# A change to a kernel

A Trainium2 kernel in raw Bass. Each change is traced through the code before it is run; then its result is given, and at the end why.

## The inputs

From the reference program:

~~~python
D_MODEL = 1024
BATCH = 1
SEQ = 512
DEPTH = 1
LRU_WIDTH = 512
LRU_BLOCKS = 8
LRU_BLOCK_DIM = LRU_WIDTH // LRU_BLOCKS
LRU_CONV = 4
LRU_C = 8.0
N_HEADS = 8
HEAD_DIM = 64
ATT_WIDTH = N_HEADS * HEAD_DIM
MIX_WIDTH = LRU_WIDTH + ATT_WIDTH
IN_WIDTH = 2 * LRU_WIDTH + 3 * ATT_WIDTH
MOBA_BLOCK = 256
MOBA_TOPK = 3
Q_CHUNK = 32
D_FF = 3072
FFN_CONV = 3
PLE_DIM = 256
EPS = 1e-6
NEG = -1e30
kernel_name = "hymba_rglru_moba_convffn_ple"
_drawn_inputs = setup_inputs
def setup_inputs(seed: int = 0) -> dict:
    key = jax.random.key(seed)
    ks = jax.random.split(key, 24)
    f32 = jnp.float32
    def nrm(k, shape, scale):
        return jax.random.normal(k, shape, f32) * scale
    def gain(k, shape):
        return 1.0 + 0.05 * jax.random.normal(k, shape, f32)
    u = jax.random.uniform(ks[9], (DEPTH, LRU_WIDTH), f32, 0.9, 0.999)
    a0 = u ** (1.0 / LRU_C)
    lru_lambda = jnp.log(a0) - jnp.log1p(-a0)
    return {
        "x": nrm(ks[0], (BATCH, SEQ, D_MODEL), 1.0),
        "p": nrm(ks[1], (DEPTH, BATCH, SEQ, PLE_DIM), 1.0),
        "ln_mix": gain(ks[2], (DEPTH, D_MODEL)),
        "w_in": nrm(ks[3], (DEPTH, D_MODEL, IN_WIDTH), D_MODEL ** -0.5),
        "conv_w": nrm(ks[4], (DEPTH, LRU_CONV, LRU_WIDTH), LRU_CONV ** -0.5),
        "conv_b": nrm(ks[5], (DEPTH, LRU_WIDTH), 0.01),
        "gate_a_w": nrm(ks[6], (DEPTH, LRU_BLOCKS, LRU_BLOCK_DIM, LRU_BLOCK_DIM), LRU_BLOCK_DIM ** -0.5),
        "gate_a_b": nrm(ks[7], (DEPTH, LRU_WIDTH), 0.01),
        "gate_x_w": nrm(ks[8], (DEPTH, LRU_BLOCKS, LRU_BLOCK_DIM, LRU_BLOCK_DIM), LRU_BLOCK_DIM ** -0.5),
        "gate_x_b": nrm(ks[10], (DEPTH, LRU_WIDTH), 0.01),
        "lru_lambda": lru_lambda,
        "q_gain": gain(ks[11], (DEPTH, HEAD_DIM)),
        "k_gain": gain(ks[12], (DEPTH, HEAD_DIM)),
        "w_out": nrm(ks[13], (DEPTH, MIX_WIDTH, D_MODEL), MIX_WIDTH ** -0.5),
        "ln_ffn": gain(ks[14], (DEPTH, D_MODEL)),
        "w_up": nrm(ks[15], (DEPTH, D_MODEL, 2 * D_FF), D_MODEL ** -0.5),
        "ffn_conv_w": nrm(ks[16], (DEPTH, FFN_CONV, D_FF), FFN_CONV ** -0.5),
        "ffn_conv_b": nrm(ks[17], (DEPTH, D_FF), 0.01),
        "w_down": nrm(ks[18], (DEPTH, D_FF, D_MODEL), D_FF ** -0.5),
        "ln_ple": gain(ks[19], (DEPTH, D_MODEL)),
        "w_ple_gate": nrm(ks[20], (DEPTH, D_MODEL, D_MODEL), D_MODEL ** -0.5),
        "w_ple_proj": nrm(ks[21], (DEPTH, PLE_DIM, D_MODEL), PLE_DIM ** -0.5),
    }
def setup_inputs(seed=0):
    import zlib
    import numpy as np
    out = dict(_drawn_inputs(seed))
    spreads = {}
    factors = {'gate_a_b': 64.0,
     'gate_x_b': 60.922,
     'q_gain': 6.474,
     'k_gain': 7.162,
     'ffn_conv_b': 8.0,
     'ln_ple': 7.356,
     'conv_b': 2.798}
    for name, (base, spread) in spreads.items():
        noise = np.random.default_rng([zlib.crc32(name.encode()), seed]).standard_normal(out[name].shape)
        drawn = base * np.exp(spread * noise) if base else spread * noise
        out[name] = __import__('jax').numpy.asarray(drawn.astype(out[name].dtype))
    for name, factor in factors.items():
        out[name] = (out[name] * factor).astype(out[name].dtype)
    return out
~~~

## The kernel

This version passes the check below. Parts that the changes do not touch are left out, as marked.

~~~python
from contextlib import ExitStack
import concourse.bass as bass
from concourse import mybir
F32 = mybir.dt.float32
F32R = mybir.dt.float32r
I32 = mybir.dt.int32
ALU = mybir.AluOpType
ACT = mybir.ActivationFunctionType
AX = mybir.AxisListType
P = 128
T = 512
TT = T // P
D = 1024
KD = D // P
# ... lines 15 to 17 left out
DH = 64
PAIRS = HEADS // 2
FF = 3072
FT = FF // P
# ... lines 22 to 24 left out
RING = 4
CW = 1024
KB = 1024
# ... lines 28 to 33 left out
C_OA = C_OL + 4
C_UP = C_OA + 4
PHASES = 3
PH_CHUNKS = 2 * FT // PHASES
PH_PAIRS = FT // PHASES // 2
C_PP = C_UP + PHASES * PH_CHUNKS
C_PG = C_PP + 1
C_PQ = C_PG + KD
# ... lines 42 to 55 left out
    for half, tiles in enumerate(halves):
# ... lines 57 to 65 left out
PV_BANK = 7
TEND = 0
FILL_BANK = [2, 3, 7, 3, 3, 3, 3, 3]
OA_BANK = [3, 4, 5, 6, 0, 1, 2, 7]
S_OFF = {3: 0, 2: 512, 0: 896, 1: 1024}
PT_OFF = {0: 0, 1: 512, 3: 896, 2: 1024}
# ... lines 72 to 76 left out
PRODUCTS = ((T3, W00, None, None), (T4, W11, None, None), (T1, W00, W11, ALU.add), (B22, W10, W00, ALU.add),
            (T7, W10, W11, ALU.subtract), (B11, W01, W11, ALU.add), (T6, W01, W00, ALU.subtract))
GIVES = (((1, 1), (3, 1)), ((0, -1), (2, -1)), ((0, 1), (3, 1)), ((1, 1), (0, -1)), ((0, 1),), ((2, 1), (3, -1)), ((3, 1),))
UNITS = [(0, 0), (1, 0), (2, 0), (0, 1), (1, 1), (2, 1)] + [(o, q) for o in range(3, 7) for q in range(2)]
N_UNITS = len(UNITS)
# ... lines 82 to 92 stand in the diff
    return c - (RING - 1)
def lows_upto(ph, u):
    return N_UNITS * ph + u + 1
def after_down(c):
    return (c - C_UP) // PH_CHUNKS if c >= C_UP + PH_CHUNKS and (c - C_UP) % PH_CHUNKS < RING and c < C_PP + RING else 0
def slope(h):
    return 2.0 ** (-8.0 * (h + 1) / HEADS)
def build(nc, x, x_t, p_t, lead_in, weights, vectors, gates, out):
    with ExitStack() as ctx:
        arena = 203 * KB
        base = [nc.sbuf_base + 31 & ~31]
        def at(name, shape, offset, dt=F32):
            return nc.alloc_sbuf_tensor_at(name, shape, dt, offset=base[0] + offset)
        def sem(name):
            return ctx.enter_context(nc.semaphore(name))
        raw = [at(f"raw{s}", [P, CW], 4 * KB * s) for s in range(RING)]
        whi = [at(f"whi{s}", [P, CW], 4 * KB * (4 + s), F32R) for s in range(RING)]
        wlo = [at(f"wlo{s}", [P, CW], 4 * KB * (8 + s), F32R) for s in range(RING)]
# ... lines 111 to 114 left out
        uhi = at("uhi", [P, KD, T], 64 * KB, F32R)
        ulo = at("ulo", [P, KD, T], 80 * KB, F32R)
# ... lines 117 to 135 left out
        gwlo = at("gwlo", [P, LT, P], BIG + 92 * KB, F32R)
        gwhi = at("gwhi", [P, LT, P], BIG + 56 * KB, F32R)
        xchi = at("xchi", [P, 2, T], BIG + 84 * KB, F32R)
# ... lines 139 to 146 stand in the diff
        back = at("back", [P, KD, T], 80 * KB)
        h3 = [at(f"h3_{m}", [P, T], BIG + off * KB) for m, off in enumerate((0, 4, 6, 10, 2, 8, 12, 14))]
        pp = at("pp", [P, KD - TT, T], BIG + 16 * KB)
# ... lines 150 to 188 left out
            return sum(len(parts(i)) for i in range(st))
        psum = ctx.enter_context(nc.psum_tensor("psum", [P, 8 * 512], F32))
        bank = [psum[:, 512 * i:512 * (i + 1)] for i in range(8)]
# ... lines 192 to 200 stand in the diff
            return mbank[4 * (f // 2 % 2) + 2 * (f % 2) + half]
        block_in = [sem(f"block_in{k}") for k in range(KD)]
        raw_in = [sem(f"raw_in{s}") for s in range(RING)]
        w_hi, w_lo = sem("w_hi"), sem("w_lo")
        chunk_done = sem("chunk_done")
# ... lines 206 to 238 left out
        g_out, f_tap, f_conv, f_gelu, v_out, f_prod, t_ok, act_hi, act_lo = (
            sem(n) for n in ("g_out", "f_tap", "f_conv", "f_gelu", "v_out", "f_prod", "t_ok", "act_hi", "act_lo"))
        y_copy = sem("y_copy")
        w_sum, d_hi, d_lo, d_step = (sem(n) for n in ("w_sum", "d_hi", "d_lo", "d_step"))
        unit_done, res_moved = sem("unit_done"), sem("res_moved")
        turned, h_ok = sem("turned"), sem("h_ok")
        p_hi, p_lo, pp_done, pp_ok = (sem(n) for n in ("p_hi", "p_lo", "pp_done", "pp_ok"))
# ... lines 246 to 249 left out
        def _(sp):
            def load(c, s):
# ... lines 252 to 259 left out
                sp.dma_start(raw[s][:, :], weights[bass.ds(c * P, P), :]).then_inc(raw_in[s], 16)
# ... lines 261 to 326 left out
            def load_held(ph, block, q):
                if ph:
                    sp.wait_ge(w_sum, SUMS * (ph - 1) + ((9, 10), (7, 8))[block][q])
                    sp.wait_ge(d_lo, lows_upto(ph - 1, 4))
                r = down_row(ph, block, q)
                sp.dma_start(source(block, q)[:, :], weights[bass.ds(r * P, P), :]).then_inc(block_in[block], 16)
            def load_ring(ph, block, q):
                sp.wait_ge(w_lo, whole_count(C_UP + PH_CHUNKS * (ph + 1) - RING + 2 * (block - 2) + q))
# ... lines 335 to 350 left out
            sp.wait_ge(chunk_done, C_PP)
            sp.dma_start(back[:, :, :], out[:, :, :]).then_inc(res_moved, 16)
            for c in range(C_PP, N_CHUNKS):
                load(c, c % RING)
                if c == C_PP + 1:
                    sp.wait_ge(w_sum, SUMS * (PHASES - 1) + 8)
                    sp.wait_ge(d_lo, lows_upto(PHASES - 1, 4))
# ... lines 358 to 365 left out
        def _(pool):
# ... lines 367 to 374 left out
            pool.wait_ge(pool_step, 3)
            nc.gpsimd.affine_select(out=dist[:, :], in_=dist[:, :], compare_op=ALU.is_ge, fill=NEG, base=T - P,
# ... lines 377 to 384 stand in the diff
                w = slice(n * 2 * P if n else P, (n + 1) * 2 * P) if n < 2 else slice((k % 2) * LRU, (k % 2 + 1) * LRU)
                pool.wait_ge(half_hi, n + 1)
# ... lines 387 to 389 left out
                nc.gpsimd.tensor_tensor(wlo[k // 2][:, w], raw[k // 2][:, w] if n else lead[:, KD + P:KD + 2 * P],
                                        whi[k // 2][:, w].bitcast(F32), ALU.subtract).then_inc(half_lo, 1)
# ... lines 392 to 394 left out
            nc.gpsimd.tensor_tensor(gwlo[:, :, :], gw[:, :, :], gwhi[:, :, :].bitcast(F32), ALU.subtract).then_inc(gw_lo, 1)
# ... lines 396 to 398 left out
            def att_split(pair):
                pool.wait_ge(att_ok, 2 * pair + 2)
                pool.wait_ge(att_hi, pair + 1)
                nc.gpsimd.tensor_tensor(mixlo[:, LT + pair, :], tmp[:, 3, :], mixhi[:, LT + pair, :].bitcast(F32),
                                        ALU.subtract).then_inc(att_lo, 1)
            def both_parts(c, s):
                pool.wait_ge(raw_in[s], 16 * (c // RING))
                pool.wait_ge(chunk_done, c - (RING - 1))
                nc.gpsimd.tensor_copy(whi[s][:, :], raw[s][:, :]).then_inc(w_hi, 1)
# ... lines 408 to 416 left out
            pool.wait_ge(prob_ok, 14)
            both_parts(C_OA + 3, 3)
# ... lines 419 to 425 stand in the diff
                nc.gpsimd.tensor_tensor(low[:, CW // 2:CW], whole[:, CW // 2:CW], high[:, CW // 2:CW].bitcast(F32),
                                        ALU.subtract).then_inc(d_lo, 1)
            for ph in range(PHASES):
                for i in range(PH_CHUNKS):
                    c = C_UP + ph * PH_CHUNKS + i
                    lo_part(c, c % RING)
                for u in range(N_UNITS):
                    unit_low(ph, u)
            for c in range(C_PP, N_CHUNKS):
                lo_part(c, c % RING)
            left = slice(0, T // 2)
# ... lines 437 to 439 left out
        def _(act):
            def hi_part(c, s, use_done=True):
                act.wait_ge(raw_in[s], (c - s) * (16 // RING) if not isinstance(c, int) else 16 * (c // RING))
                if use_done:
# ... lines 444 to 450 stand in the diff
                    act.wait_ge(row_sq, j - 1)
                nc.scalar.activation(junk[0][:, :], xtok[:, j, :], ACT.Square, accum_out=ss1[:, j:j + 1]).then_inc(row_sq, 1)
            def norm_x(c):
                act.wait_ge(block_in[c], 16)
                nc.scalar.activation(uhi[:, c, :], res[:, c, :], ACT.Copy,
                                     scale=lead[:, c:c + 1]).then_inc(u_hi, 1)
            def hi_half(k):
                h = slice((k % 2) * LRU, (k % 2 + 1) * LRU)
                act.wait_ge(half_in[k - 1], 16)
                nc.scalar.activation(whi[k // 2][:, h], raw[k // 2][:, h], ACT.Copy).then_inc(half_hi, 1)
            act.wait_ge(ident_ok, 1)
            nc.scalar.activation(ones_r[:, :], ones[:, :], ACT.Copy).then_inc(ones_ok, 1)
# ... lines 463 to 481 left out
            for j in range(TT):
                nc.scalar.activation(diag_lo[:, j * P:(j + 1) * P], ident[:, :], ACT.Copy, scale=rstd_lo[:, j:j + 1]).then_inc(diag_ok, 1)
# ... lines 484 to 490 left out
            def keep_conv(m):
                act.wait_ge(conv_step, 3 * (m + 1))
                if m < 2:
                    nc.scalar.activation(xchi[:, m, :], bank[m][:, :], ACT.Copy).then_inc(xc_hi, 1)
                nc.scalar.activation(lx[:, m, :], bank[m][:, :], ACT.Copy).then_inc(lx_ok, 1)
            def hi_conv(m):
                act.wait_ge(lx_ok, m + 1)
                act.wait_ge(gates_done, 2)
                nc.scalar.activation(xchi[:, m % 2, :], lx[:, m, :], ACT.Copy).then_inc(xc_hi, 1)
# ... lines 500 to 504 left out
            nc.scalar.activation(gwhi[:, :, :], gw[:, :, :], ACT.Copy).then_inc(gw_hi, 1)
# ... lines 506 to 582 left out
            def top_scale(st):
                act.wait_ge(rinv_ok, st + 1)
                for n, (e, i, _, _) in enumerate(parts(st)):
                    if i >= TT - 2:
                        v = prob[(2 * (st // 2) + e) % 4][:, S_OFF[i]:S_OFF[i] + (i + 1) * P]
                        nc.scalar.activation(v, v, ACT.Copy, scale=sm[:, st % 2, 15 + n:16 + n]).then_inc(top_ok, 1)
            for n, j in enumerate(V_ORDER):
                if n < TT - 1:
                    act.wait_ge(v_rows, n + 1)
                else:
                    act.wait_ge(chunk_done, C_V + 4)
# ... lines 594 to 596 left out
            def move_values(h):
# ... lines 598 to 600 left out
                to, of = DH * (h % 2), DH * (1 - h % 2)
                nc.scalar.activation(tmp[to:to + DH, 2, :], bank[PV_BANK][of:of + DH, :], ACT.Copy).then_inc(pv_moved, 1)
            def hi_att(pair):
                act.wait_ge(att_ok, 2 * pair + 2)
                nc.scalar.activation(mixhi[:, LT + pair, :], tmp[:, 3, :], ACT.Copy).then_inc(att_hi, 1)
# ... lines 606 to 609 left out
            for h in range(HEADS):
                for part, (c0, b, w, _) in enumerate(TURNED):
# ... lines 612 to 614 left out
                    nc.scalar.activation(prThi[h % 2][:, c0:c0 + w], bank[b][:, 0:w], ACT.Copy).then_inc(prT_hi, 1)
# ... lines 616 to 635 left out
            for s in range(4):
                norm_hi(2 * s)
                norm_hi(2 * s + 1)
                hi_part(C_UP + s, s)
# ... lines 640 to 644 left out
            hi_part(C_UP + RING, 0)
            hi_part(C_UP + RING + 1, 1)
            hi_part(C_UP + RING + 2, 2)
            act.wait_ge(ms_ok, 2)
            nc.scalar.activation(rbc[:, :], rbc[:, :], ACT.Sqrt).then_inc(std_ok, 1)
# ... lines 650 to 656 stand in the diff
                act.wait_ge(f_conv, f * 2 + 2)
                nc.scalar.activation(ytile[f % 4], ytile[f % 4], ACT.Gelu_apprx_tanh,
                                     bias=vec[:, f + V_FCB:f + V_FCB + 1]).then_inc(f_gelu, 1)
            def act_pair(pair):
                act.wait_ge(f_prod, 2 * pair + 2)
                nc.scalar.activation(yquad[pair % 2][:, 3, :], up_bank(2 * pair + 1, 1)[:, HALF:T], ACT.Copy).then_inc(y_copy, 1)
                act.wait_ge(y_copy, pair + 1)
                if pair >= PH_PAIRS:
# ... lines 665 to 682 stand in the diff
                else:
                    n = SUM_UNITS.index(u)
                    whole = ws[SUM_AT[n]]
                    act.wait_ge(w_sum, SUMS * ph + n + 1)
                nc.scalar.activation(high[:, :], whole[:, :], ACT.Copy).then_inc(d_hi, 1)
            def norm_ple(m):
                act.wait_ge(h_ok, m + 1)
                nc.scalar.activation(uhi[:, m, :], h3[m][:, :], ACT.Copy,
                                     scale=vec[:, V_LN_PLE + m:V_LN_PLE + m + 1]).then_inc(u_hi, 1)
            def square_ple(m):
# ... lines 693 to 699 stand in the diff
                    act.wait_ge(pp_done, t + 1)
                else:
                    act.wait_ge(chunk_done, C_PP + 1)
                nc.scalar.activation(pp[:, t, :], gbank[t][:, :], ACT.Copy).then_inc(pp_ok, 1)
            for ph in range(PHASES):
                for p in range(PH_PAIRS):
                    pair = ph * PH_PAIRS + p
                    f, c = 2 * pair, up_chunk(2 * pair, 0)
# ... lines 708 to 733 stand in the diff
                        hi_part(C_UP + PH_CHUNKS * (ph + 1) + s, s)
            act.wait_ge(p_in, 16)
            act.wait_ge(w_sum, SUMS * PHASES)
            for k in range(2):
                nc.scalar.activation(pThi[:, k, :], ptok[:, k, :], ACT.Copy).then_inc(p_hi, 1)
            hi_part(C_PP, 0)
            hi_part(C_PP + 1, 1)
# ... lines 741 to 744 left out
            hi_part(C_PP + 2, 2)
            norm_ple(2)
            norm_ple(3)
            hi_part(C_PP + 3, 3)
# ... lines 749 to 773 left out
        def _(dve):
            V = nc.vector
            def split_u(m, n, gain):
                dve.wait_ge(u_hi, n + 1)
                V.scalar_tensor_tensor(ulo[:, m, :], res[:, m, :],
                                       lead[:, m:m + 1] if n < 2 else vec[:, m + gain:m + gain + 1], uhi[:, m, :].bitcast(F32),
                                       ALU.mult, ALU.subtract).then_inc(u_lo, 1)
            dve.wait_ge(block_in[0], 16)
            V.tensor_scalar(wg[:, :], lead[:, KD:KD + P], lead[:, 0:1], None, ALU.mult).then_inc(wg_ok, 1)
            V.tensor_copy(whi[0][:, P:2 * P], lead[:, KD + P:KD + 2 * P]).then_inc(half_hi, 1)
            dve.wait_ge(half_in[KD - 1], 16)
            V.tensor_copy(whi[0][:, 2 * P:LRU], raw[0][:, 2 * P:LRU]).then_inc(half_hi, 1)
# ... lines 786 to 1024 left out
            def split_sum(n):
# ... lines 1026 to 1028 left out
                V.tensor_tensor(acc_lo[:, :], acc[:, :], acc_hi[:, :].bitcast(F32), ALU.subtract).then_inc(acc_split, 1)
            split_sum(1)
            dve.wait_ge(sos_done, 1)
            V.tensor_scalar(rbc[:, :], mbank[7][:, :], 1.0 / D, EPS, ALU.mult, ALU.add).then_inc(ms_ok, 1)
# ... lines 1033 to 1035 left out
            def up_gate(f):
                dve.wait_ge(chunk_done, up_chunk(f, 0) + 1)
# ... lines 1038 to 1045 left out
            def up_value(f):
                dve.wait_ge(chunk_done, up_chunk(f, 1) + 1)
# ... lines 1048 to 1057 left out
            def pair_sums(pair):
# ... lines 1059 to 1061 left out
                if pair:
                    dve.wait_ge(act_lo, 2 * pair)
                V.tensor_tensor(ts[:, 0, :], quad[:, 0, :], even[:, HALF:T], ALU.add).then_inc(t_ok, 1)
                dve.wait_ge(y_copy, pair + 1)
                V.tensor_tensor(ts[:, 3, :], even[:, HALF:T], quad[:, 3, :], ALU.subtract).then_inc(t_ok, 1)
                V.tensor_tensor(ts[:, 1, :], odd[:, 0:HALF], quad[:, 3, :], ALU.add).then_inc(t_ok, 1)
                V.tensor_tensor(ts[:, 2, :], quad[:, 0, :], odd[:, 0:HALF], ALU.subtract).then_inc(t_ok, 1)
                V.tensor_tensor(ts[:, 4, :], quad[:, 0, :], odd[:, HALF:T], ALU.add).then_inc(t_ok, 1)
            def low_plain(pair):
                dve.wait_ge(act_hi, 2 * pair + 1)
                V.tensor_tensor(alo[:, pair % PH_PAIRS, 0:2, :], yquad[pair % 2][:, 0:4:3, :], ahi[:, pair % PH_PAIRS, 0:2, :].bitcast(F32),
                                ALU.subtract).then_inc(act_lo, 1)
            def low_sums(pair):
                dve.wait_ge(act_hi, 2 * pair + 2)
                dve.wait_ge(t_ok, 5 * (pair + 1))
                V.tensor_tensor(alo[:, pair % PH_PAIRS, 2:7, :], ts[:, :, :], ahi[:, pair % PH_PAIRS, 2:7, :].bitcast(F32),
                                ALU.subtract).then_inc(act_lo, 1)
            def weight_sum(ph, n):
# ... lines 1080 to 1091 stand in the diff
            written = {}
            given = [0]
            def give(ph, o):
                dve.wait_ge(unit_done, N_UNITS * ph + PRODUCT_UNITS[o])
                if ph == 0 and o == 0:
                    dve.wait_ge(res_moved, 16)
                    dve.wait_ge(sqr, KD)
                first = 2 * (o % 4)
                for idx, sign in GIVES[o]:
                    m, h = divmod(idx, 2)
                    for tiles in ([slice(0, 2)] if o % 4 != 2 else [slice(0, 1), slice(1, 2)]):
                        b = (3, 0, 2, 6)[o % 4] if tiles.start == 0 else 5
                        wide = tiles.stop - tiles.start
                        src = psum[:, 512 * b:512 * (b + wide)].rearrange("p (t w) -> p t w", w=T)
                        dst = tok[:, 2 * h + tiles.start:2 * h + tiles.stop, m * T:(m + 1) * T]
                        if ph == 0 and o < 2:
                            ins = V.tensor_scalar(dst, src, float(sign), None, ALU.mult)
                        else:
                            dve.wait_ge(d_step, written[idx])
                            ins = V.tensor_tensor(dst, dst, src, ALU.add if sign > 0 else ALU.subtract)
                        ins.then_inc(d_step, 1)
                        given[0] += 1
                    written[idx] = given[0]
# ... lines 1115 to 1119 left out
            def low_ple(m):
                dve.wait_ge(u_hi, 2 * KD + m + 1)
                V.scalar_tensor_tensor(ulo[:, m, :], h3[m][:, :], vec[:, V_LN_PLE + m:V_LN_PLE + m + 1],
                                       uhi[:, m, :].bitcast(F32), ALU.mult, ALU.subtract).then_inc(u_lo, 1)
# ... lines 1124 to 1128 left out
            for ph in range(PHASES):
                for p in range(PH_PAIRS):
                    pair = ph * PH_PAIRS + p
# ... lines 1132 to 1136 left out
                    up_value(f)
                    up_product(f)
                    if p >= 2:
# ... lines 1140 to 1152 stand in the diff
                    V.memset(acc[:, :], 0.0).then_inc(lru_step, 1)
                    dve.wait_ge(lru_step, n_step[0] + 1)
                weight_sum(ph, 6)
                give(ph, 0)
                weight_sum(ph, 7)
                give(ph, 1)
                weight_sum(ph, 8)
                weight_sum(ph, 9)
                give(ph, 2)
                give(ph, 3)
                give(ph, 4)
                if ph < PHASES - 1:
                    give(ph, 5)
                    give(ph, 6)
            for k in range(2):
                dve.wait_ge(p_hi, k + 1)
                V.tensor_tensor(pTlo[:, k, :], ptok[:, k, :], pThi[:, k, :].bitcast(F32), ALU.subtract).then_inc(p_lo, 1)
            add_back(0)
            add_back(1)
            give(PHASES - 1, 5)
            low_ple(0)
            low_ple(1)
# ... lines 1175 to 1182 stand in the diff
            add_back(6)
            low_ple(5)
            add_back(7)
# ... lines 1186 to 1191 left out
            V.tensor_scalar(rbc[:, :], gbank[7][:, :], 1.0 / D, EPS, ALU.mult, ALU.add).then_inc(ms_ok, 1)
# ... lines 1193 to 1195 left out
            def scale_gate(m, c):
                V.tensor_tensor(sg[:, m, c], gbank[m][:, c], rbc[:, c], ALU.mult).then_inc(gate_ok, 1)
# ... lines 1198 to 1203 left out
            for m in range(KD - 1):
                dve.wait_ge(chunk_done, C_PG + m + 1)
# ... lines 1206 to 1209 left out
            for m in range(TT, KD - 1):
                dve.wait_ge(pp_done, m)
                finish(m, m, whole, gbank[m - TT][:, :])
            halves = [slice(half * (T // 2), (half + 1) * (T // 2)) for half in range(2)]
            dve.wait_ge(chunk_done, C_PG + KD)
# ... lines 1215 to 1218 left out
            V.tensor_tensor(sg[:, KD - 1, halves[0]], sg[:, KD - 1, halves[0]], gbank[3][:, 0:T // 2], ALU.mult).then_inc(mul_ok, 1)
# ... lines 1220 to 1222 left out
        def _(pe):
# ... lines 1224 to 1228 left out
            def channels(c, s, o, vhi, vlo, k0, n_k, start, stop, w0=0, done=True, before=None):
                pe.wait_ge(w_lo, whole_count(c))
                for k in range(n_k):
                    if before:
                        before(k)
                    w = slice((w0 + k) * P, (w0 + k + 1) * P)
                    last = three(o, whi[s][:, w], wlo[s][:, w], vhi[:, k0 + k, :], vlo[:, k0 + k, :],
                                 start and k == 0, stop and k == n_k - 1)
                if done:
                    last.then_inc(chunk_done, 1)
            def tokens(c, s, o, vhi, vlo, k0, start, stop, rows=None, between=None):
                pe.wait_ge(w_lo, c - (RING - 1))
                for j in range(TT):
                    for k in range(2):
                        t, w = slice(j * P, (j + 1) * P), slice(k * T, (k + 1) * T)
                        last = three(o[j][:, :], vhi[:, k0 + k, t], vlo[:, k0 + k, t], whi[s][:, w], wlo[s][:, w],
# ... lines 1245 to 1251 left out
            def x_lru(k):
# ... lines 1253 to 1270 left out
                for m in range(first, LT):
                    if k == 0 and m == 2:
                        pe.wait_ge(half_lo, 2)
                    last = mm(bank[m][:, :], wlo[s][:, w[m]], uhi[:, k, :], start=False, stop=False)
                if k % 2:
                    last.then_inc(chunk_done, 1)
            def x_lru_last(m):
                for k in (KD - 2, KD - 1):
# ... lines 1279 to 1282 left out
                    last = three(bank[m][:, :], whi[3][:, w], wlo[3][:, w], uhi[:, k, :], ulo[:, k, :], False, k == KD - 1)
# ... lines 1284 to 1301 left out
            def gate_pair(s):
# ... lines 1303 to 1306 left out
                for t in (s, s + 1):
                    for n, (w, x) in enumerate(((gwhi, xchi), (gwhi, xclo), (gwlo, xchi))):
                        for e in range(2):
                            r = slice(DH * e, DH * (e + 1))
                            last = mm(bank[4 + 2 * (t % 2) + e][:, :], w[r, t, :], x[r, t % 2, :], start=n == 0, stop=n == 2)
# ... lines 1312 to 1318 left out
            def turn(w):
                pe.wait_ge(qk_norm_ok, TT * (w + 1))
                for r in range(PAIRS):
                    for j in range(TT):
                        last = nc.tensor.transpose(bank[4 * w + r][:, j * P:(j + 1) * P],
# ... lines 1324 to 1335 left out
            def stacked_scores(st):
# ... lines 1337 to 1341 left out
                for _, i, b, c0 in parts(st):
                    w = (i + 1) * P
                    q = qT[e][:, p, i * P:w]
                    if i == 0:
                        both = bank[b][:, c0:c0 + 2 * P].rearrange("p (n c) -> p n c", c=P)
                        last = mm(both, q, k[:, :, 0:P], start=True, stop=True)
                    else:
                        for term in range(2):
                            last = mm(bank[b][:, c0:c0 + w], q, k[:, term, 0:w], start=term == 0, stop=term == 1)
                    if i in (0, 3):
                        last.then_inc(s_done, 1)
            def scores(st):
# ... lines 1354 to 1359 left out
                for half, term, i, b, c0 in score_order():
# ... lines 1361 to 1368 left out
                    last = mm(bank[score_bank(st, b)][:, c0:c0 + w], q, k, start=term == 0, stop=term == 2)
# ... lines 1370 to 1373 left out
            def turn_probs(h):
# ... lines 1375 to 1380 left out
                for c0, b, _, key_tiles in TURNED:
                    for kt in key_tiles:
                        for i in range(kt, TT):
                            src = prob[h % 4][:, S_OFF[i] + kt * P:S_OFF[i] + (kt + 1) * P]
                            at_ = PT_OFF[kt] - c0 + (i - kt) * P
                            last = nc.tensor.transpose(bank[b][:, at_:at_ + P], src, ident[:, :])
                    last.then_inc(pt_done, 1)
            def values(h):
# ... lines 1389 to 1393 left out
                for kt in range(TT):
                    w = T - kt * P
                    v = vs[:, kt, h, :]
                    for n, src in enumerate((prThi[h % 2], prTlo[h % 2])):
                        last = mm(bank[PV_BANK][:, kt * P:T], v, src[:, PT_OFF[kt]:PT_OFF[kt] + w],
                                  start=kt == 0 and n == 0, stop=kt == TT - 1 and n == 1)
                last.then_inc(pv_done, 1)
            def out_lru(h):
# ... lines 1402 to 1412 left out
                for k in range(LT):
                    w = slice(k * 2 * P + (h % 2) * P, k * 2 * P + (h % 2 + 1) * P)
                    last = three(bank[FILL_BANK[h]][:, :], whi[s][:, w], wlo[s][:, w], mixhi[:, k, :], mixlo[:, k, :],
                                 k == 0, k == LT - 1)
                last.then_inc((half_done, chunk_done)[h % 2], 1)
            def out_att(s, tiles):
                pe.wait_ge(w_lo, C_OA + s - (RING - 1))
                for k, half in sorted(((k, half) for k in tiles for half in range(2)), key=lambda o: (o[0] // 2, o[1])):
# ... lines 1421 to 1425 left out
                    last = three(bank[OA_BANK[2 * s + half]][:, :], whi[s][:, w], wlo[s][:, w],
                                 mixhi[:, LT + k, :], mixlo[:, LT + k, :], k == 0, k == PAIRS - 1)
                if tiles[-1] == PAIRS - 1:
                    last.then_inc(chunk_done, 1)
# ... lines 1430 to 1466 left out
            def channel_sum(k):
                if k == 4:
                    pe.wait_ge(acc_split, 2)
                    mm(mbank[7][:, :], ones_r[:, :], acc_hi[:, :], start=True, stop=False)
                    mm(mbank[7][:, :], ones_r[:, :], acc_lo[:, :], start=False, stop=True).then_inc(sos_done, 1)
            for s in range(2, 4):
                channels(C_UP + s, s, mbank[s][:, :], uhi, ulo, 0, KD, True, True,
                         before=channel_sum if s == 3 else None)
            for s in range(4):
                if s == 3:
                    pe.wait_ge(ms_ok, 2)
                channels(C_UP + 4 + s, s, mbank[4 + s][:, :], uhi, ulo, 0, KD, True, True)
            def up_pair(pair):
                ph, p = divmod(pair, PH_PAIRS)
                for t in range(2):
                    for half in range(2):
                        f = 2 * pair + t
                        c = up_chunk(f, half)
                        if p >= 2:
# ... lines 1486 to 1496 stand in the diff
                elif q == 0:
                    pe.wait_ge(d_step, GIVEN[6] * ph + GIVEN[o - 4])
                pe.wait_ge(d_lo, lows_upto(ph, u))
                for k in range(2):
                    pair = 2 * q + k
                    pe.wait_ge(act_lo, 2 * (PH_PAIRS * ph + pair) + (1 if x < 2 else 2))
                    w = slice(k * T, (k + 1) * T)
                    for j in range(2):
                        t = slice(j * P, (j + 1) * P)
                        last = three(mbank[2 * (o % 4) + j][:, :], ahi[:, pair, x, t], alo[:, pair, x, t], high[:, w], low[:, w],
                                     pair == 0, pair == 3)
                last.then_inc(unit_done, 1)
            def turn_back(m):
                for j in range(TT):
                    last = nc.tensor.transpose(turn_bank[m][:, j * P:(j + 1) * P], tok[:, j, m * P:(m + 1) * P], ident[:, :])
                last.then_inc(turned, 1)
            for pair in range(2, PH_PAIRS):
                up_pair(pair)
            for ph in range(PHASES):
# ... lines 1516 to 1524 left out
                if ph < PHASES - 1:
                    for pair in range(PH_PAIRS * (ph + 1), PH_PAIRS * (ph + 2)):
                        up_pair(pair)
            def project(s, t, o, c):
                for k in range(2):
                    w = slice(k * T + t * P, k * T + (t + 1) * P)
                    last = three(o, whi[s][:, w], wlo[s][:, w], pThi[:, k, c], pTlo[:, k, c], k == 0, k == 1)
                return last
            pe.wait_ge(p_lo, 2)
            pe.wait_ge(d_step, GIVEN[6] * (PHASES - 1) + GIVEN[5])
            pe.wait_ge(w_lo, whole_count(C_PP))
            for t in range(TT):
                if t == 2:
                    pe.wait_ge(d_step, GIVEN[6] * PHASES)
# ... lines 1539 to 1545 stand in the diff
            def channel_sum_3(k):
                if k == 0:
                    pe.wait_ge(acc_split, 4)
                    mm(gbank[7][:, :], ones_r[:, :], acc_hi[:, :], start=True, stop=False)
                    mm(gbank[7][:, :], ones_r[:, :], acc_lo[:, :], start=False, stop=True).then_inc(sos_done, 1)
            for m in range(KD - 1):
                if m < TT:
# ... lines 1553 to 1569 stand in the diff
    import concourse.bacc as bacc
    from concourse.bass_utils import run_bass_kernel_spmd
    a = {name: np.asarray(v) for name, v in inputs.items()}
# ... lines 1573 to 1582 left out
    chunks += [chunk(w_up, 0, KD, half * FF + f * P, P) for f in range(FT) for half in range(2)]
# ... lines 1584 to 1595 left out
        pair = (a["gate_a_w"][b], a["gate_x_w"][b])
# ... lines 1597 to 1609 left out
~~~

## The check

Each version is built for the chip and then run in the instruction-level simulator with its race detector on. The run must end, and the outputs must be finite and agree with the reference within bounds. A version can fail by a data race, a semaphore race, a deadlock, NaN or inf, wrong values, a read of memory that it has not written, or a refusal by the build. The simulator fills memory that was never written with NaN and refuses most reads of bytes that still belong to an earlier tile.

## Change 1, to the kernel above

~~~diff
--- before.py
+++ after.py
@@ -82,11 +82,13 @@
 PRODUCT_UNITS = [UNITS.index((o, 1)) + 1 for o in range(7)]
 SUM_UNITS = [u for u, (o, _) in enumerate(UNITS) if PRODUCTS[o][2] is not None]
 SUMS = len(SUM_UNITS)
-SUM_AT = (0, 1, 0, 3, 1, 2, 0, 3, 2, 1)
+SUM_AT = (0, 1, 3, 0, 1, 2, 3, 0, 2, 1)
 GIVE_OPS = [len(g) * (2 if o % 4 == 2 else 1) for o, g in enumerate(GIVES)]
 GIVEN = [sum(GIVE_OPS[:o + 1]) for o in range(7)]
 def up_chunk(f, half):
     return C_UP + 2 * f + half
+def split_slot(c):
+    return (c + 2 * min((c - C_UP) // PH_CHUNKS, PHASES)) % RING if c >= C_UP else c % RING
 def down_row(ph, block, q):
     return N_CHUNKS + 8 * ph + 2 * block + q
 def whole_count(c):
@@ -139,8 +141,6 @@
         xclo = at("xclo", [P, 2, T], BIG + 88 * KB, F32R)
         ahi = at("ahi", [P, PH_PAIRS, 7, HALF], BIG, F32R)
         alo = at("alo", [P, PH_PAIRS, 7, HALF], BIG + 28 * KB, F32R)
-        ehi = [at(f"ehi{i}", [P, CW], (152 + 4 * i) * KB, F32R) for i in range(3)]
-        elo = [at(f"elo{i}", [P, CW], (164 + 4 * i) * KB, F32R) for i in range(3)]
         held = [at(f"held{i}", [P, CW], (176 + 4 * i) * KB) for i in range(4)]
         ws = [at(f"ws{i}", [P, CW], off * KB) for i, off in enumerate((212, 216, 192, 196))]
         tok = at("tok", [P, TT, D], 48 * KB)
@@ -192,9 +192,9 @@
         mbank = [bank[i] for i in (3, 4, 0, 1, 2, 5, 6, 7)]
         gbank = [mbank[i] for i in (2, 3, 6, 7, 4, 5, 0, 1)]
         turn_bank = [mbank[i] for i in (6, 7, 0, 1, 4, 5, 0, 1)]
-        def unit_slot(u):
-            i = u % 7
-            return (ehi[i], elo[i]) if i < 3 else (whi[i - 3], wlo[i - 3])
+        def unit_slot(ph, u):
+            i = (u + 2 * ph) % RING
+            return whi[i], wlo[i]
         def source(block, q):
             return held[2 * block + q] if block < 2 else raw[2 * block - 4 + q]
         def up_bank(f, half):
@@ -377,8 +377,9 @@
                                     pattern=[[-1, T]], channel_multiplier=1).then_inc(dist_ok, 1)
             def lo_part(c, s):
                 pool.wait_ge(w_hi, whole_count(c) if isinstance(c, int) else c - (RING - 1))
-                nc.gpsimd.tensor_tensor(wlo[s][:, 0:CW // 2], raw[s][:, 0:CW // 2], whi[s][:, 0:CW // 2].bitcast(F32), ALU.subtract)
-                nc.gpsimd.tensor_tensor(wlo[s][:, CW // 2:CW], raw[s][:, CW // 2:CW], whi[s][:, CW // 2:CW].bitcast(F32),
+                to = split_slot(c) if isinstance(c, int) else s
+                nc.gpsimd.tensor_tensor(wlo[to][:, 0:CW // 2], raw[s][:, 0:CW // 2], whi[to][:, 0:CW // 2].bitcast(F32), ALU.subtract)
+                nc.gpsimd.tensor_tensor(wlo[to][:, CW // 2:CW], raw[s][:, CW // 2:CW], whi[to][:, CW // 2:CW].bitcast(F32),
                                         ALU.subtract).then_inc(w_lo, 1)
             for n in range(KD + 1):
                 k = max(n - 1, 0)
@@ -419,7 +420,7 @@
             att_split(2)
             def unit_low(ph, u):
                 o, q = UNITS[u]
-                high, low = unit_slot(u)
+                high, low = unit_slot(ph, u)
                 whole = source(PRODUCTS[o][1], q) if PRODUCTS[o][2] is None else ws[SUM_AT[SUM_UNITS.index(u)]]
                 pool.wait_ge(d_hi, N_UNITS * ph + u + 1)
                 nc.gpsimd.tensor_tensor(low[:, 0:CW // 2], whole[:, 0:CW // 2], high[:, 0:CW // 2].bitcast(F32), ALU.subtract)
@@ -444,7 +445,8 @@
                     act.wait_ge(chunk_done, c - (RING - 1))
                 if isinstance(c, int) and after_down(c):
                     act.wait_ge(unit_done, N_UNITS * (after_down(c) - 1) + 11 + s)
-                nc.scalar.activation(whi[s][:, :], raw[s][:, :], ACT.Copy).then_inc(w_hi, 1)
+                to = split_slot(c) if isinstance(c, int) else s
+                nc.scalar.activation(whi[to][:, :], raw[s][:, :], ACT.Copy).then_inc(w_hi, 1)
             def square_x(j):
                 act.wait_ge(x_in[j], 16)
                 if j:
@@ -650,7 +652,7 @@
             def tap_up(f):
                 act.wait_ge(g_out, f + 1)
                 if f >= 8 and f % 8 in (0, 2):
-                    act.wait_ge(d_lo, lows_upto(f // 8 - 1, 11 + f % 8 // 2))
+                    act.wait_ge(d_lo, lows_upto(f // 8 - 1, 10 + f % 8))
                 nc.scalar.activation(ytile[f % 4], up_bank(f, 0), ACT.Identity, bias=0.0,
                                      scale=vec[:, f + V_FCW + 2 * FT:f + V_FCW + 2 * FT + 1]).then_inc(f_tap, 1)
             def gelu_up(f):
@@ -665,18 +667,16 @@
                     act.wait_ge(unit_done, N_UNITS * (pair // PH_PAIRS))
                 nc.scalar.activation(ahi[:, pair % PH_PAIRS, 0:2, :], yquad[pair % 2][:, 0:4:3, :], ACT.Copy).then_inc(act_hi, 1)
                 if pair % PH_PAIRS == PH_PAIRS - 1:
-                    unit_high(pair // PH_PAIRS, 6)
+                    unit_high(pair // PH_PAIRS, 3)
                 act.wait_ge(t_ok, 5 * (pair + 1))
                 nc.scalar.activation(ahi[:, pair % PH_PAIRS, 2:7, :], ts[:, :, :], ACT.Copy).then_inc(act_hi, 1)
             def unit_high(ph, u):
                 o, q = UNITS[u]
-                high, low = unit_slot(u)
-                if u >= 7:
-                    act.wait_ge(unit_done, N_UNITS * ph + u - 6)
-                elif u >= 3:
-                    act.wait_ge(chunk_done, C_UP + PH_CHUNKS * (ph + 1) - RING + u - 2)
-                elif ph:
-                    act.wait_ge(unit_done, N_UNITS * (ph - 1) + u + 8)
+                high, low = unit_slot(ph, u)
+                if u >= RING:
+                    act.wait_ge(unit_done, N_UNITS * ph + u - RING + 1)
+                else:
+                    act.wait_ge(chunk_done, C_UP + PH_CHUNKS * (ph + 1) - RING + u + 1)
                 if PRODUCTS[o][2] is None:
                     whole = source(PRODUCTS[o][1], q)
                     act.wait_ge(block_in[PRODUCTS[o][1]], 16 + 32 * (ph + 1))
@@ -693,7 +693,7 @@
                 if m >= 4:
                     act.wait_ge(acc_ok, KD + m - 3)
                 elif m % 2 == 0:
-                    act.wait_ge(d_lo, lows_upto(PHASES - 1, 12 - m // 2))
+                    act.wait_ge(d_lo, lows_upto(PHASES - 1, 12 - m))
                 nc.scalar.activation(tmp[:, m % 4, :], h3[m][:, :], ACT.Square).then_inc(sqr, 1)
             def keep_pp(t):
                 if t < TT - 1:
@@ -708,26 +708,23 @@
                     tap_up(f)
                     if p == PH_PAIRS - 1:
                         unit_high(ph, 0)
-                        unit_high(ph, 1)
                     elif pair:
                         hi_part(c + RING, 0)
                     gelu_up(f)
                     if p == PH_PAIRS - 1:
-                        unit_high(ph, 2)
-                        unit_high(ph, 3)
+                        unit_high(ph, 1)
                     elif pair:
                         hi_part(c + RING + 1, 1)
                     tap_up(f + 1)
                     if p == PH_PAIRS - 1:
-                        unit_high(ph, 4)
-                        unit_high(ph, 5)
+                        unit_high(ph, 2)
                     elif pair:
                         hi_part(c + RING + 2, 2)
                     gelu_up(f + 1)
                     if p < PH_PAIRS - 1:
                         hi_part(c + RING + 3, 3)
                     act_pair(pair)
-                for u in range(7, N_UNITS):
+                for u in range(RING, N_UNITS):
                     unit_high(ph, u)
                 if ph < PHASES - 1:
                     for s in range(RING):
@@ -1080,12 +1077,12 @@
                 u = SUM_UNITS[n]
                 o, q = UNITS[u]
                 _, a, b, op = PRODUCTS[o]
-                if n in (3, 5):
-                    dve.wait_ge(act_lo, 2 * (PH_PAIRS * ph + (2 if n == 3 else 3)) + 1)
-                elif n >= 2:
-                    dve.wait_ge(d_lo, lows_upto(ph, {2: 2, 4: 5, 6: 6, 7: 7, 8: 9, 9: 8}[n]))
+                if n in (2, 5):
+                    dve.wait_ge(act_lo, 2 * (PH_PAIRS * ph + (2 if n == 2 else 3)) + 1)
+                elif n >= 3:
+                    dve.wait_ge(d_lo, lows_upto(ph, {3: 2, 4: 5, 6: 6, 7: 7, 8: 9, 9: 8}[n]))
                 elif ph:
-                    dve.wait_ge(d_lo, lows_upto(ph - 1, 10 if n == 0 else 13))
+                    dve.wait_ge(d_lo, lows_upto(ph - 1, 11 if n == 0 else 13))
                 for block in (a, b):
                     dve.wait_ge(block_in[block], 16 + 32 * (ph + 1))
                 V.tensor_tensor(ws[SUM_AT[n]][:, :], source(a, q)[:, :], source(b, q)[:, :], op).then_inc(w_sum, 1)
@@ -1140,13 +1137,14 @@
                         weight_sum(ph, 2 * p - 4)
                     up_gate(f + 1)
                     up_conv(f + 1)
-                    if p >= 2:
-                        weight_sum(ph, 2 * p - 3)
+                    if p == 2:
+                        weight_sum(ph, 1)
                     up_value(f + 1)
                     up_product(f + 1)
                     pair_sums(pair)
                     low_plain(pair)
                 low_sums(pair)
+                weight_sum(ph, 3)
                 weight_sum(ph, 4)
                 weight_sum(ph, 5)
                 if ph == 0:
@@ -1175,8 +1173,8 @@
             add_back(2)
             add_back(3)
             low_ple(2)
+            give(PHASES - 1, 6)
             low_ple(3)
-            give(PHASES - 1, 6)
             add_back(4)
             add_back(5)
             low_ple(4)
@@ -1486,11 +1484,11 @@
                             pe.wait_ge(*((f_conv, 2 * f - 6), (t_ok, 5 * (pair - 1)))[half])
                         elif t == 0 and half == 0:
                             pe.wait_ge(d_step, GIVEN[6] * (ph - 1) + GIVEN[5 + p])
-                        channels(c, c % RING, mbank[4 * (p % 2) + 2 * t + half][:, :], uhi, ulo, 0, KD, True, True)
+                        channels(c, split_slot(c), mbank[4 * (p % 2) + 2 * t + half][:, :], uhi, ulo, 0, KD, True, True)
             def unit(ph, u):
                 o, q = UNITS[u]
                 x, last_pair = PRODUCTS[o][0], PH_PAIRS * ph + 3
-                high, low = unit_slot(u)
+                high, low = unit_slot(ph, u)
                 if q == 0 and o < 4:
                     pe.wait_ge(f_conv, 16 * ph + (12, 12, 14, 16)[o])
                     pe.wait_ge(t_ok, 5 * (last_pair + o // 2))
@@ -1539,7 +1537,7 @@
                     pe.wait_ge(h_ok, 4)
                     for m in range(4, KD):
                         turn_back(m)
-                last = project(C_PP % RING, t, gbank[t][:, :], slice(0, T))
+                last = project(split_slot(C_PP), t, gbank[t][:, :], slice(0, T))
                 last.then_inc(pp_done if t < TT - 1 else chunk_done, 1)
             def gate_first(k):
                 pe.wait_ge(u_lo, 2 * KD + k + 1)
@@ -1553,17 +1551,17 @@
                     pe.wait_ge(pp_ok, m + 1)
                 else:
                     pe.wait_ge(h_ok, KD)
-                channels(C_PG + m, (C_PG + m) % RING, gbank[m][:, :], uhi, ulo, 0, KD, True, True,
+                channels(C_PG + m, split_slot(C_PG + m), gbank[m][:, :], uhi, ulo, 0, KD, True, True,
                          before={0: gate_first, 3: channel_sum_3}.get(m))
             pe.wait_ge(w_lo, whole_count(C_PQ))
             for t in range(TT - 1):
                 pe.wait_ge(gate_ok, t + 1)
-                project(C_PQ % RING, t, gbank[t][:, :], slice(0, T)).then_inc(pp_done, 1)
+                project(split_slot(C_PQ), t, gbank[t][:, :], slice(0, T)).then_inc(pp_done, 1)
             pe.wait_ge(ms_ok, 3)
-            channels(C_PG + KD - 1, (C_PG + KD - 1) % RING, gbank[KD - 1][:, :], uhi, ulo, 0, KD, True, True)
+            channels(C_PG + KD - 1, split_slot(C_PG + KD - 1), gbank[KD - 1][:, :], uhi, ulo, 0, KD, True, True)
             for half in range(2):
                 pe.wait_ge(gate_ok, TT + half)
-                project(C_PQ % RING, TT - 1, gbank[TT - 1 + half][:, 0:T // 2],
+                project(split_slot(C_PQ), TT - 1, gbank[TT - 1 + half][:, 0:T // 2],
                         slice(half * (T // 2), (half + 1) * (T // 2))).then_inc(last_done, 1)
 def kernel(**inputs):
     import numpy as np
~~~

### Trace

1. Hunks in order.
 - `SUM_AT`: sums 2, 3, 6 and 7 change `ws` slot. `split_slot(c)` is added.
 - `ehi`/`elo` (152 to 176 KB) are removed. `unit_slot(ph, u)` now returns `whi`/`wlo[(u+2*ph)%4]`.
 - `lo_part`, `hi_part`: the split goes to slot `to`; `raw[s]` is unchanged. `unit_low` now passes `ph` to `unit_slot`.
 - `tap_up`, `square_ple`: new `d_lo` thresholds.
 - `act_pair`: `unit_high(…, 3)` instead of 6. `unit_high`: new waits on `unit_done`/`chunk_done`.
 - ACT loop: units 0, 1, 2 are spread through the last pair, and the tail starts at `RING`.
 - `weight_sum`: new waits. DVE: sum 3 moves behind `low_sums`, and `give(PHASES - 1, 6)` moves before `low_ple(3)`.
 - PE: `split_slot` in `channels` and `project`.

2. Tables. `UNITS` gives u0=(0,0), u1=(1,0), u2=(2,0), u3=(0,1), u4=(1,1), u5=(2,1), u6=(3,0), up to u13=(6,1). `SUM_UNITS` is 2, 5, 6, 7, …, 13, so sum n≥2 feeds unit n+4. PH_CHUNKS is 16 and PH_PAIRS is 4. `hi_part(C_UP + s, s)` puts C_UP on a multiple of 4.

3. Do units 0 to 3 overwrite up weights still in use? In phase ph the last chunks C_UP+16(ph+1)-4+u have slot (u+2ph)%4, the slot of unit u. ACT waits `chunk_done, C_UP + PH_CHUNKS * (ph + 1) - RING + u + 1`, the completion of that chunk. Phase 0: unit 0 waits for chunk 12 in slot 0. Phase 1: units 0 to 3 use slots 2, 3, 0, 1, and so do chunks 28 to 31. The Pool's read of `whi` precedes that matmul through `w_lo`. The guard is exact.

4. Units 4 to 13: `act.wait_ge(unit_done, N_UNITS * ph + u - RING + 1)` means unit u-4 is finished, and it holds the same slot. For u=4 the count is 1, for u=13 it is 10. The Pool's `unit_low` follows `d_hi`, so `wlo` inherits the guard.

5. Does the next phase's first chunk land on a live unit? `hi_part` waits `N_UNITS * (after_down(c) - 1) + 11 + s`, so unit 10+s is done. That unit sits in (10+s+2ph)%4 = (s+2+2ph)%4. Chunk s of phase ph+1 has slot (s+2ph+2)%4, which is equal. For C_PP+s, `min(…, PHASES)` is 3, giving (s+6)%4 = (s+2)%4; phase 2's unit 10+s is in (14+s)%4, the same. `after_down` covers C_PP to C_PP+3.

6. Inside a phase and from C_PP on the shift is constant, so `chunk_done, c - (RING - 1)` still releases the preceding tenant. Phase 0 has shift 0, so the untouched `channels(C_UP + s, s, …)` and `C_UP + 4 + s` calls read the right slots. `up_pair`, the gate channels and all the `project` calls use `split_slot`. Register-valued `c` keeps `to = s`; the printed int calls below C_UP have `s == c % RING`.

7. `ws` slots after the change: ws0 holds sums 0, 3, 7; ws1 holds 1, 4, 9; ws2 holds 5, 8; ws3 holds 2, 6. Overwrite waits:
 - n=3 waits low u2 (sum 0);
 - n=4 waits u5 (sum 1);
 - n=6 waits u6 (sum 2);
 - n=7 waits u7 (sum 3);
 - n=8 waits u9 (sum 5);
 - n=9 waits u8 (sum 4);
 - the next phase's n=0 waits u11 (sum 7);
 - the next phase's n=1 waits u13 (sum 9).
 Each names the last tenant. `d_lo` of a unit follows its `d_hi`, so ACT's read is covered too.

8. Which yquad does ws3 overlap? The layout lines are left out, but the old `tap_up` waits pair `ytile[0]` with u11 (old ws3) and `ytile[2]` with u12 (ws2). The old `act_lo` waits agree: pair 2 before ws3, pair 3 before ws2. Now n=2 is first into ws3 and takes the pair-2 wait. `low_plain(2)` waits ACT's `act_hi` for the same quad and stands earlier on DVE, at the end of p=2, so the moved write at p=3 has no live reader in those lines. `tap_up` now waits 10+0 (u10, last in ws3) and 10+2 (u12, last in ws2). `square_ple` waits 12 for m=0 and 10 for m=2, the same two tenants on the overlap the old thresholds imply.

9. Could ACT stall on units 0 to 3? Unit 0 follows `tap_up(6)`, which already implies chunk 12 done. Units 1, 2 and 3 need chunks 13, 14 and 15. Their highs were issued at p=2 as `c+RING` and onward. PE's own waits for pair 3 are `2 * f - 6` and `5 * (pair - 1)`, satisfied by earlier pairs. Unit 2 needs sum 0, issued by DVE at p=2. Unit 3 needs no sum. ACT therefore reaches the second `act_hi` of pair 3, and `low_sums(3)` on DVE can run.

10. Could DVE then lock with ACT? After `low_sums(3)`, sum 3 needs low u2, already issued. Sum 4 needs low u5, whose high needs unit 1 done and sum 1; unit 1 needs pair work that precedes this point. Sum 5 needs only `act_lo`. Sum 6 needs low u6: unit 2 done and sum 2, which exist. `give(0)` needs units 0 to 3. Sum 7 needs low u7: unit 3 done and sum 3. `give(1)` needs unit 4. Sum 8 needs low u9: unit 5 done and sum 5. Sum 9 needs low u8. PE's waits for o=4, 5, 6 are gives 0, 1, 2, and give 2 needs only `PRODUCT_UNITS[2]` = 6 units. Units 10 to 13 need units 6 to 9 and sums 6 to 9. No cycle closes.

11. The increments of `w_sum` remain in order n=0 to 9: n=0 and 1 at p=2, n=2 at p=3, then 3 onward. The `load_held` and C_PP+1 thresholds keep their meaning, since the operands of each sum are unchanged.

12. Does the earlier `give(PHASES - 1, 6)` block its own source? It waits `unit_done` 42. Unit 13 needs give 2, its low and `act_lo`, none of which comes from `low_ple(3)`. The printed PE waits on `u_lo` come later, at the gates. `give` writes `tok` (48 to 64 KB), `low_ple(3)` writes `ulo` (80 KB on), and `add_back(3)` stays ahead of both. PE lines 1516 to 1524 are left out; no printed line ties them to `low_ple(3)`.

13. Removing `ehi`/`elo` removes only their own WAR wait; all printed users go through `unit_slot`. Types and engines of the operands are as before: F32R splits in the `whi`/`wlo` ring.

14. Weighing. The riskiest new access is a unit's high written over a ring slot still feeding PE, above all at phase turns. `11 + s` together with the two-slot shift closes it on one side, and `chunk_done … - RING + u + 1` on the other. The moved ws3 write is closed by the pair-2 `act_lo` wait. No race, cycle or wrong slot came out, so the forecast is that the version should pass; the remaining doubt is the left-out lines.

Verdict before the run: it passes the check (chance of passing: 90 in 100).

### Result

The version passed the check. It also gave the right result on a Trainium2 chip.

## Why change 1 passed

A near version deadlocked:

~~~text
DeadlockException: Deadlock detected!
simulate(): machine quiescent with 18 timeline(s) still parked — deadlock:
  core 0 I-1447: parked on SemWait { wait: SyncWait { sync_type: semaphore, id: 218, ant_name: Some("g_out"), wait_mode: sem_ge_imm, wait_value: Some(8), wait_reg: None }, receive_overhead_ns: 8 }
  core 0 I-2583: parked on SemWait { wait: SyncWait { sync_type: semaphore, id: 230, ant_name: Some("d_lo"), wait_mode: sem_ge_imm, wait_value: Some(3), wait_reg: None }, receive_overhead_ns: 11 }
[cut]
~~~

From that version to this one (the hunks that bear on the fault; 4 others are left out):

~~~diff
--- before.py
+++ after.py
@@ -83,5 +83,5 @@
 SUM_UNITS = [u for u, (o, _) in enumerate(UNITS) if PRODUCTS[o][2] is not None]
 SUMS = len(SUM_UNITS)
-SUM_AT = (0, 1, 0, 3, 1, 2, 0, 3, 2, 1)
+SUM_AT = (0, 1, 3, 0, 1, 2, 3, 0, 2, 1)
 GIVE_OPS = [len(g) * (2 if o % 4 == 2 else 1) for o, g in enumerate(GIVES)]
 GIVEN = [sum(GIVE_OPS[:o + 1]) for o in range(7)]
@@ -1078,10 +1078,10 @@
                 o, q = UNITS[u]
                 _, a, b, op = PRODUCTS[o]
-                if n in (3, 5):
-                    dve.wait_ge(act_lo, 2 * (PH_PAIRS * ph + (2 if n == 3 else 3)) + 1)
-                elif n >= 2:
-                    dve.wait_ge(d_lo, lows_upto(ph, {2: 2, 4: 5, 6: 6, 7: 7, 8: 9, 9: 8}[n]))
+                if n in (2, 5):
+                    dve.wait_ge(act_lo, 2 * (PH_PAIRS * ph + (2 if n == 2 else 3)) + 1)
+                elif n >= 3:
+                    dve.wait_ge(d_lo, lows_upto(ph, {3: 2, 4: 5, 6: 6, 7: 7, 8: 9, 9: 8}[n]))
                 elif ph:
-                    dve.wait_ge(d_lo, lows_upto(ph - 1, 10 if n == 0 else 13))
+                    dve.wait_ge(d_lo, lows_upto(ph - 1, 11 if n == 0 else 13))
                 for block in (a, b):
                     dve.wait_ge(block_in[block], 16 + 32 * (ph + 1))
~~~

The tightest place is sum 2. DVE runs `weight_sum(ph, 2 * p - 4)` at p=3, ahead of `up_gate(f + 1)`. ACT now runs `unit_high(ph, 2)` behind `tap_up(f + 1)`, since unit 2 shares a ring slot with an up chunk.

In the near version sum 2 reuses `ws[0]` after sum 0, so its table entry `2: 2` waits for `d_lo` 3 in phase 0, which is unit 2's low part. With the ACT order of this version, which the printed hunks leave alone, that needs ACT to get past `tap_up(7)`, which waits for `g_out` 8. The body of `up_gate` is left out; from its place and name, `g_out` 8 is read as the increment of `up_gate(7)`, queued behind sum 2 on DVE. The two waits close a cycle. The message shows both values: I-1447 on `g_out` 8 and I-2583 on `d_lo` 3. It names no engine; ACT and DVE are likely.

Here `SUM_AT` puts sum 2 in `ws[3]`, and `if n in (2, 5)` makes it wait for `act_lo` 5 in phase 0. `low_plain(2)`, earlier on DVE, supplies that. Sum 3, which now needs unit 2's low part, comes after `low_sums(pair)`.

The kernel before change 1 kept the old wait safely because it issued unit 2 between `gelu_up(f)` and `tap_up(f + 1)`. The rule comes from code and message: each queue waits in program order.

The trace in hindsight. The forecast was right. Step 8 decided most: the pair-2 `act_lo` wait of sum 2 is met by `low_plain(2)`, earlier on DVE. Steps 9 and 10 found no cycle, but did not set `tap_up(7)`'s `g_out` 8 against sum 2's place before `up_gate(7)`, where the near version locked. Recounted and correct: the slots in steps 3 to 5, the ws tenants in step 7, and `unit_done` 42 in step 12. 

Step 8's overlap of ws and ytile was inferred from old waits, and step 12 leaned on left-out PE lines; the simulator and chip passes support both for this version.

To carry over. When a unit's work moves later on one engine's queue to share a ring slot, check every wait on its result in another engine's queue, and see whether what the moved work now stands behind is produced after that wait.
